# A change to a kernel

A Trainium2 kernel in raw Bass. Each change is traced through the code before it is run; then its result is given, and at the end why.

## The inputs

From the reference program:

~~~python
D_MODEL = 1024
BATCH = 1
SEQ = 1024
DEPTH = 1
D_MIX = D_MODEL
N_BRANCH = 3
LRU_HEADS = 4
LRU_BLOCK = D_MIX // LRU_HEADS
LRU_CONV_WIDTH = 4
LRU_C = 8.0
HGRN_HEADS = 8
HGRN_DK = D_MIX // HGRN_HEADS
HGRN_DV = D_MIX // HGRN_HEADS
HGRN_CHUNK = 64
GATE_CLIP = 30.0
CONF_WIDTH = 31
MEM_LEN = 256
XA_HEADS = 4
XA_HEAD_DIM = D_MODEL // XA_HEADS
D_FF = 4 * D_MODEL
EPS = 1e-6
IN_SPLIT_SIZES = (D_MIX, D_MIX,
                  D_MIX, D_MIX, D_MIX, D_MIX,
                  D_MIX, D_MIX,
                  N_BRANCH * D_MODEL)
N_IN = sum(IN_SPLIT_SIZES)
kernel_name = "hybrid_rglru_hgrn2_conformer_block"
~~~

The reference program's inputs, by name, type and shape:

~~~text
x: float32 [1, 1024, 1024]
mem: float32 [1, 256, 1024]
hgrn_lower_bounds: float32 [1, 1024]
norm_pre_mix: float32 [1, 1024]
norm_post_mix: float32 [1, 1024]
w_in: float32 [1, 1024, 11264]
lru_conv_w: float32 [1, 4, 1024]
lru_conv_b: float32 [1, 1024]
lru_wx: float32 [1, 4, 256, 256]
lru_bx: float32 [1, 1024]
lru_wa: float32 [1, 4, 256, 256]
lru_ba: float32 [1, 1024]
lru_lambda: float32 [1, 1024]
hgrn_norm_g: float32 [1, 128]
conf_dw_w: float32 [1, 31, 1024]
conf_dw_b: float32 [1, 1024]
conf_ln_g: float32 [1, 1024]
conf_ln_b: float32 [1, 1024]
w_branch: float32 [1, 3, 1024, 1024]
w_mix_out: float32 [1, 1024, 1024]
norm_pre_xa: float32 [1, 1024]
norm_post_xa: float32 [1, 1024]
mem_norm_g: float32 [1, 1024]
xa_wq: float32 [1, 1024, 1024]
xa_wkv: float32 [1, 1024, 2048]
xa_wo: float32 [1, 1024, 1024]
norm_pre_mlp: float32 [1, 1024]
norm_post_mlp: float32 [1, 1024]
mlp_w1: float32 [1, 1024, 4096]
mlp_w2: float32 [1, 4096, 1024]
~~~

## The kernel

This version passes the check below. Parts that the changes do not touch are left out, as marked.

~~~python
from contextlib import ExitStack
import concourse.bass as bass
from concourse import mybir
F32 = mybir.dt.float32
F32R = mybir.dt.float32r
U8 = mybir.dt.uint8
ACT = mybir.ActivationFunctionType
ALU = mybir.AluOpType
AX_X = mybir.AxisListType.X
P = 128
D = 1024
T = 1024
M = 256
KB = D // P
HALF = T // 2
# ... lines 16 to 21 stand in the diff
CLIP = 30.0
LRU_C = 8.0
DK_SCALE = float(P) ** -0.5
XA_HEADS = 4
XA_SCALE = float(D // XA_HEADS) ** -0.5
MT = M // P
# ... lines 28 to 30 left out
LRU_W = 16
CONF_W = LRU_W + LW
# ... lines 33 to 56 left out
class Steps:
    def __init__(self, eng, sem):
        self.eng, self.sem, self.base, self.k = eng, sem, 0, 0
    def at(self, ins):
        ins.then_inc(self.sem, 1)
        self.k += 1
        return self.base + self.k
    def wait(self, value):
        self.eng.wait_ge(self.sem, value)
    def loop(self, per, start=0):
        self.per, self.start, self.before = per, start, self.base + self.k
    def body(self, i):
        self.base, self.k = self.before + (i - self.start) * self.per, 0
    def end(self, n):
# ... lines 71 to 76 left out
def first(i):
    return type(i) is int and i == 0
def build(nc, xT, memT, wall, lru_gates, params, masks, ident_in, out):
    with ExitStack() as ctx:
        def sem(name):
            return ctx.enter_context(nc.semaphore(name))
        def sems(name, n=2):
            return [sem(f"{name}{i}") for i in range(n)]
        origin = -(-nc.sbuf_base // 64) * 64
        def at(name, offset, shape, dt=F32):
            return nc.alloc_sbuf_tensor_at(name, shape, dt, offset=origin + offset)
        ROW = T * 4
# ... lines 89 to 95 stand in the diff
        WGT = 1472 + 4 * KB * NP + 512 + 64
        w_raw = at("w_raw", WGT, [P, 2, KB, P])
        w_hi = at("w_hi", WGT + 2 * ROW, [P, 2, KB, P], F32R)
        w_lo = at("w_lo", WGT + 4 * ROW, [P, 2, KB, P], F32R)
        w_kv = at("w_kv", WGT + 2 * ROW, [P, 4, KB, P])
        KV_SLOT = (0, 2, 1, 3)
        M0 = N_CONF // 2
        HT = WGT + 6 * ROW
# ... lines 104 to 106 left out
        CONV = HT + 16 * ROW
        PAD = CW - 1
        UB = (T + PAD + 2) * 4
        ub = [at(f"ub{p}", CONV + p * UB, [P, T + PAD]) for p in range(2)]
# ... lines 111 to 116 stand in the diff
        kv_sb = [at(f"kv{i}", CONV + 2 * i * ROW, s, F32R) for i, s in
                 enumerate(([P, KB, M], [P, KB, M], [P, MT, D], [P, MT, D]))]
        macc = [at(f"macc{h}", CONV + h * 4 * ROW, [P, KB, HALF]) for h in range(2)]
        gst = [at(f"gst{i}", ARENA + (18 + i) * ROW, [P, 2, HALF]) for i in range(2)]
        cdev = at("cdev", HT + 8 * ROW, [P, KB, T])
# ... lines 122 to 128 stand in the diff
        k_t = at("k_t", ARENA + 12 * ROW, [P, 2, M])
        m_rt = at("m_rt", ARENA + 12 * ROW + 2 * M * 4, [P, MT])
        m_id = at("m_id", ARENA + 13 * ROW, [P, MT, P])
        mem_sq = at("mem_sq", ARENA + 14 * ROW, [P, KB, M])
        x_acc = at("x_acc", ARENA + 16 * ROW, [P, T])
        x_r = at("x_r", ARENA + 17 * ROW, [P, T])
        m_acc = at("m_acc", ARENA + 18 * ROW, [P, M])
        m_r = at("m_r", ARENA + 18 * ROW + 1024, [P, M])
# ... lines 137 to 147 left out
        lg_lo = at("lg_lo", L + 8 * ROW, [P, 2, 2, 2 * P], F32R)
        lgx = at("lgx", L + 9 * ROW, [P, 2, T])
        lga = at("lga", L + 11 * ROW, [P, 2, T])
        lsq = at("lsq", L + 13 * ROW, [P, 2, T])
# ... lines 152 to 163 stand in the diff
        hg["oc"] = at("hg_oc", CONV + 2 * UB + ROW, [P, T])
        hg["rt"] = at("hg_rt", CONV + 2 * UB + 2 * ROW, [P, T])
        yb_hi = [at(f"yb_hi{s}", ARENA + s * 8 * ROW, [P, KB, HALF], F32R) for s in range(2)]
        yb_lo = [at(f"yb_lo{s}", ARENA + s * 8 * ROW + 4 * ROW, [P, KB, HALF], F32R) for s in range(2)]
        yst = [at(f"yst{i}", ARENA + (16 + i) * ROW, [P, 2, HALF]) for i in range(2)]
        nt = [at(f"nt{i}", ARENA + (17 - i) * ROW, [P, 2, HALF]) for i in range(2)]
        xs_mix = at("xs_mix", ARENA + 8 * ROW, [P, 4, 2, HALF])
# ... lines 171 to 183 left out
        ps = [ctx.enter_context(nc.psum_tensor(f"ps{u}", [P, T], F32)) for u in range(2)]
        xa = ctx.enter_context(nc.psum_tensor("xa", [P, T], F32))
        xb = ctx.enter_context(nc.psum_tensor("xb", [P, T], F32))
# ... lines 187 to 211 left out
        def one(d, t):
            return d[bass.ds(t, 1)].rearrange("t p n -> p (t n)")
        par_in, ident_loaded, mask_in, mem_in = sem("par_in"), sem("ident_loaded"), sem("mask_in"), sems("mem_in")
# ... lines 215 to 221 left out
        evac = sems("evac")
# ... lines 223 to 230 left out
        conv_done, conv_stored, glu_stored, glu_loaded = sem("conv_done"), sem("conv_stored"), sem("glu_stored"), sems("glu_loaded")
# ... lines 232 to 235 left out
        hsig, hsigq, hsigg, diag_done, lv_ready, lv_done, lv_free = (
            sem(s) for s in ("hsig", "hsigq", "hsigg", "diag_done", "lv_ready", "lv_done", "lv_free"))
        vtr_done, vtok_done, kr_ready, ktr_done, krt_done, ds_done, state_ready = (
            sem(s) for s in ("vtr_done", "vtok_done", "kr_ready", "ktr_done", "krt_done", "ds_done", "state_ready"))
        out_done, osq_done, oc_done, hstat_done, hrt_done, hy_ready, hy_stored, hy_free = (
            sem(s) for s in ("out_done", "osq_done", "oc_done", "hstat_done", "hrt_done", "hy_ready", "hy_stored", "hy_free"))
# ... lines 242 to 254 left out
        q_hi_done, kv_loaded = sem("q_hi_done"), sem("kv_loaded")
        sc_done, nmax_ready, exp_done, p_ready, tr_done, pt_hi_done, pt_split, pv_done, o_hi_done, o_split = (
            sem(s) for s in ("sc_done", "nmax_ready", "exp_done", "p_ready", "tr_done", "pt_hi_done", "pt_split",
# ... lines 258 to 263 stand in the diff
            def mm3(out, wh, wl, xh, xl, start, stop):
                nc.tensor.matmul(out, wh, xh, start=start, stop=False)
                nc.tensor.matmul(out, wh, xl, start=False, stop=False)
# ... lines 267 to 270 left out
            def product(u, out, hi, lo, cols=slice(None)):
                for k in range(KB):
                    mm = mm3(out, w_hi[:, u, k], w_lo[:, u, k], hi[:, k, cols], lo[:, k, cols], k == 0, k == KB - 1)
                return mm
# ... lines 275 to 281 left out
            def half_pair(m, r, hi, lo, between=None):
                for u in range(2):
# ... lines 284 to 287 left out
                    product(u, half_bank(u, r), hi, lo).then_inc(mm_done, 1)
# ... lines 289 to 292 left out
            def keys_tile(n):
                slot = KV_SLOT[n % 4]
                pe.wait_ge(kvw_loaded[slot], 16 * (n // 4 + 1))
                if n >= 4:
                    pe.wait_ge(evac[n % 2], n // 2 - 1)
                for k in range(KB):
                    if n == 0 and k % 4 == 0:
                        pe.wait_ge(mem_scaled, k // 4 + 1)
                    mm = nc.tensor.matmul(key_bank(n), w_kv[:, slot, k], mem_g[:, k], start=k == 0, stop=k == KB - 1)
                mm.then_inc(mm_done, 1)
            def values_tile(n):
                slot, group, pair = KV_SLOT[n % 4], (n - KB) // 4, n % 4
                pe.wait_ge(kvw_loaded[slot], 16 * (n // 4 + 1))
                for mt in range(MT):
                    if n == KB:
                        pe.wait_ge(evac[mt], KB // 2)
                    for k in range(2):
                        mm = nc.tensor.matmul(ps[mt][:, group * HALF:(group + 1) * HALF],
# ... lines 311 to 313 left out
                mm.then_inc(mm_done, 1)
            keys_tile(0)
            pe.wait_ge(mem_acc_done, 1)
            nc.tensor.matmul(xa[:, 0:M], ones[:], m_acc[:], start=True, stop=True).then_inc(mem_stat, 1)
# ... lines 318 to 320 left out
            for n in range(2):
                cols = slice(n * HALF, (n + 1) * HALF)
                mm = nc.tensor.matmul(xb[:, cols], ones[:], x_acc[:, cols], start=True, stop=True)
            mm.then_inc(x_stat, 1)
# ... lines 325 to 330 left out
            with pe.Fori(0, KB // 2) as b:
# ... lines 332 to 338 left out
                for p in range(2):
                    for g, acc in enumerate((xa, xb)):
                        if p:
                            pe.wait_ge(lgate_done, 4 * b + g + 1)
                        for n in range(2):
                            cols = slice(n * HALF, (n + 1) * HALF)
                            for k in range(2):
                                w = slice(p * P, (p + 1) * P)
                                mm = mm3(acc[:, cols], lg_hi[:, g, k, w], lg_lo[:, g, k, w],
# ... lines 348 to 353 stand in the diff
                return mm
# ... lines 355 to 385 stand in the diff
                    cols = slice(n * HALF, (n + 1) * HALF)
                    mm = nc.tensor.matmul(xa[:, cols], ones[:], hg["osq"][:, cols], start=True, stop=True)
                mm.then_inc(hstat_done, 1)
            def tiles_beside_tail(m, h):
                take(m, 0)
                half_of(0, 0)
                level(h - 1, LEVELS)
# ... lines 393 to 400 left out
            for h in runs(pe, KB):
# ... lines 402 to 410 left out
                if not first(h):
                    pe.wait_ge(oc_done, h)
                per_chunk(NCH, lambda c, ch: nc.tensor.matmul(
                    xb[:, ch], hg["k"][:, ch], hg["q"][:, ch], start=True, stop=True)).then_inc(diag_done, 1)
# ... lines 415 to 427 left out
                per_chunk(NCH, lambda c, ch: nc.tensor.transpose(xa[:, ch], hg["vt"][:, ch], ident[:])).then_inc(vtr_done, 1)
# ... lines 429 to 432 left out
            def all_tokens_sum(acc, ready, count, done):
                pe.wait_ge(ready, count)
                for n in range(2):
                    cols = slice(n * HALF, (n + 1) * HALF)
                    mm = nc.tensor.matmul(xa[:, cols], ones[:], acc[:, cols], start=True, stop=True)
# ... lines 438 to 472 left out
            def scores(h, hd):
                for st in range(ST):
# ... lines 475 to 477 left out
                    bank = xb[:, (c % 2) * HALF:(c % 2) * HALF + M]
                    rows = slice(st * P, (st + 1) * P)
                    for k in range(2):
                        t = 2 * hd + k
                        mm = mm3(bank, yb_hi[h][:, t, rows], yb_lo[h][:, t, rows], kh[:, t], kl[:, t], k == 0, k == 1)
                    mm.then_inc(sc_done, 1)
            def probs_turn(h, hd):
                i = h * XA_HEADS + hd
                pe.wait_ge(p_ready, ST * (i + 1))
                for mt in range(MT):
                    for st in range(ST):
                        at0 = mt * HALF + st * P
                        mm = nc.tensor.transpose(xa[:, at0:at0 + P], prob[i % 2][:, st, mt * P:(mt + 1) * P], ident[:])
                mm.then_inc(tr_done, 1)
            def values(h, hd):
# ... lines 493 to 499 left out
                for dt in range(2):
                    t = 2 * hd + dt
                    for mt in range(MT):
                        w = slice(t * P, (t + 1) * P)
                        mm = mm3(spare[dt], vh[:, mt, w], vl[:, mt, w], pt_hi[:, mt], pt_lo[:, mt], mt == 0, mt == MT - 1)
# ... lines 505 to 535 left out
        def _(dve):
            v = nc.vector
            s = Steps(dve, dve_step)
            def done(ins):
                s.wait(s.at(ins))
# ... lines 541 to 547 left out
            def add(out, a, b):
                return v.tensor_tensor(out, a, b, ALU.add)
            def mul(out, a, b):
                return v.tensor_tensor(out, a, b, ALU.mult)
# ... lines 552 to 563 left out
            for i in range(2):
                dve.wait_ge(mem_in[i], 16)
                rows = slice(4 * i, 4 * i + 4)
                v.tensor_tensor(mem_g[:, rows], mem[:, rows],
                                der[:, NEG + NEG_GAINS.index(G_MEM), rows].rearrange("p (k o) -> p k o", o=1).to_broadcast([P, 4, M]),
                                ALU.mult).then_inc(mem_scaled, 1)
            dve.wait_ge(mem_sq_done, 2)
            v.tensor_reduce(m_acc[:], mem_sq[:].rearrange("p k m -> p m k"), AX_X, ALU.add).then_inc(mem_acc_done, 1)
            dve.wait_ge(mem_rt, 1)
            done(newton(m_r[:], m_acc[:], xa[:, 0:M], 1.0 / D))
            def token_scales():
                dve.wait_ge(ident_loaded, 16)
                for mt in range(MT):
                    done(mul(m_id[:, mt], m_r[:, mt * P:(mt + 1) * P], ident[:]))
                v.tensor_reduce(m_rt[:], m_id[:], AX_X, ALU.add).then_inc(mem_normed, 1)
                for gain in NEG_GAINS[1:]:
                    done(negated(gain))
# ... lines 581 to 588 stand in the diff
                done(sub(LB, TM, TM))
                affine(LB1, LB, -1.0, 1.0)
                done(v.tensor_scalar(TZ, TW, 2.0, None, ALU.add))
                done(v.reciprocal(TZ, TZ))
                done(mul(TZ, TW, TZ))
                done(mul(TZ2, TZ, TZ))
                done(v.tensor_scalar(TP, TZ2, 1.0 / 15.0, None, ALU.mult))
# ... lines 596 to 601 left out
            def keys_scaled(n):
# ... lines 603 to 606 left out
                mul(k_t[:, n % 2], key_bank(n), m_r[:]).then_inc(k_scaled, 1)
# ... lines 608 to 610 left out
            def square_sums(k):
                dve.wait_ge(xsq_done, k + 1)
                if k == 0:
                    ins = v.tensor_copy(x_acc[:], xsq[:, 0])
                else:
                    dve.wait_ge(xacc_done, k)
                    ins = add(x_acc[:], x_acc[:], xsq[:, k % 2])
                ins.then_inc(xacc_done, 1)
# ... lines 619 to 649 left out
            def conv_taps(src, c, taps, base):
                for j in taps:
                    w = pc(c, CONF_W + j)
                    acc = cacc[j % 2][:]
                    if j == CW - 1:
                        s.wait(base + j - 1)
                        ins = v.scalar_tensor_tensor(cout[:], src[:, j:j + T], w, acc, ALU.mult, ALU.add)
                    elif j >= 2:
                        s.wait(base + j - 1)
                        ins = v.scalar_tensor_tensor(acc, src[:, j:j + T], w, acc, ALU.mult, ALU.add)
                    elif j == 0:
                        ins = affine(acc, src[:, 0:T], w, pc(c, CONF_B))
                    else:
                        ins = v.tensor_scalar(acc, src[:, j:j + T], w, None, ALU.mult)
# ... lines 664 to 684 left out
            for i in runs(dve, KB // 2 - 1):
# ... lines 686 to 695 left out
                last = conv_taps(ub[0], 2 * i, range(16, CW), base)
# ... lines 697 to 704 left out
            with dve.Fori(0, KB // 2) as b:
# ... lines 706 to 710 left out
                for p in range(2):
# ... lines 712 to 714 left out
                    for j in range(1, LW):
                        ins = v.scalar_tensor_tensor(lxc[:, p], lxb[p][:, j:j + T], pc(c, LRU_W + j), lxc[:, p], ALU.mult, ALU.add)
                        if j < LW - 1:
                            done(ins)
                    ins.then_inc(xc_ready, 1)
# ... lines 720 to 723 left out
                for p in range(2):
                    dve.wait_ge(lgate_done, 4 * b + 2 * p + 2)
                    ca = der[:, 2, bass.ds(2 * b + p, 1)]
                    v.tensor_scalar(lga[:, p], lga[:, p], ca, -1e-6, ALU.mult, ALU.min).then_inc(la_ready, 1)
                    gated.append(s.at(mul(lgx[:, p], lgx[:, p], lxc[:, p])))
                for p in range(2):
                    dve.wait_ge(ldec_done, 2 * b + p + 1)
                    v.scalar_tensor_tensor(ltanh[:, p], lsq[:, p], 1.0, ltanh[:, p], ALU.add, ALU.mult).then_inc(lm_ready, 1)
                for p in range(2):
                    dve.wait_ge(lmult_done, 2 * b + p + 1)
                    s.wait(gated[p])
                    done(mul(lgx[:, p], lgx[:, p], lsq[:, p]))
                    s.wait(s.at(v.tensor_tensor_scan(lga[:, p], ldec[:, p], lgx[:, p], 0.0, ALU.mult, ALU.add)))
# ... lines 737 to 773 stand in the diff
                if first(h):
                    w = pc(c, CONF_W + i)
                    if i == 0:
                        dve.wait_ge(glu_loaded[0], 16)
                        s.at(affine(late[0][:], ub[1][:, 0:T], w, pc(c, CONF_B)))
                    else:
                        s.at(v.tensor_scalar(late[1][:], ub[1][:, 1:1 + T], w, None, ALU.mult))
                    return
                if i < 2:
                    s.wait(s.base)
                else:
                    s.wait(late_step[i - 2])
                acc = late[i % 2][:]
                j = 4 * h - 2 + i
                late_step[i] = s.at(v.scalar_tensor_tensor(acc, ub[1][:, bass.ds(j, T)], par[:, c, bass.ds(CONF_W + j, 1)], acc,
                                                           ALU.mult, ALU.add))
            late_step = {}
            def states(h):
                dve.wait_ge(ylru_stored, 16 * KB // 2)
                dve.wait_ge(ds_done, h)
# ... lines 794 to 801 stand in the diff
            def gated_output(h, m):
                dve.wait_ge(evac[1], m)
                dve.wait_ge(oc_done, h)
                return s.at(v.scalar_tensor_tensor(gg[:], gg[:], -1.0, hg["oc"][:], ALU.mult, ALU.mult))
            def normed_output(h, gated):
                dve.wait_ge(hrt_done, h)
                done(newton(hg["rt"][:], hg["nw"][:], xa[:], 1.0 / P))
                s.wait(gated)
                mul(gg[:], gg[:], hg["rt"][:]).then_inc(hy_ready, 1)
            def head(h):
                m = N_HG // 2 + 2 * h
                if not first(h):
                    scores_out(h - 1, LEVELS)
# ... lines 815 to 825 stand in the diff
                lb, lb1 = (der[:, i, bass.ds(h, 1)] for i in (0, 1))
                dve.wait_ge(hsig, 2 * h + 2)
# ... lines 828 to 840 stand in the diff
                dve.wait_ge(ylru_stored, 16 * KB // 2)
                queries(h, 2, last)
                if not first(h):
                    normed_output(h, gated)
                dve.wait_ge(diag_done, h + 1)
                v.tensor_tensor(hg["attn"][:].rearrange("p (n c) -> p n c", c=CHUNK), xb[:].rearrange("p (n c) -> p n c", c=CHUNK),
                                ident[:].rearrange("p (o c) -> p o c", o=1).to_broadcast([P, NCH, CHUNK]), ALU.mult).then_inc(lv_free, 1)
                dve.wait_ge(lv_free, (LEVELS + 1) * h + 1)
# ... lines 849 to 855 stand in the diff
                dve.wait_ge(hy_free, h + 1)
                v.scalar_tensor_tensor(gg[:], ps[1][:], pc(h, HG_G), sp_[:], ALU.mult, ALU.mult).then_inc(evac[1], 1)
                s.wait(widen(h, LEVELS))
                mul(hg["kr"][:], k[:], b[:]).then_inc(kr_ready, 1)
                scores_out(h, LEVELS - 1)
# ... lines 861 to 867 stand in the diff
            s.end(KB)
            scores_out(KB - 1, LEVELS)
            states(KB)
            last = s.base + s.k
            s.wait(last)
            c = KB - 2
            last = s.at(v.scalar_tensor_tensor(late[0][:], ub[1][:, CW - 1:CW - 1 + T], pc(c, CONF_W + CW - 1), late[0][:],
                                               ALU.mult, ALU.add))
# ... lines 876 to 878 left out
            def centred(p):
# ... lines 880 to 884 left out
                for u in range(2):
                    mul(yst[p % 2][:, u], cdev[:, 2 * j + u, cols], crs[:, cols]).then_inc(y_pre, 1)
# ... lines 887 to 892 left out
            for i in range(KB // 2):
                dve.wait_ge(glu_loaded[1 - i % 2], 16 * ((i + 1) // 2) + 16)
                cout_free(i + KB // 2, True)
                last = conv_taps(ub[i % 2], 2 * i + 1, range(CW), s.base + s.k)
# ... lines 897 to 917 left out
            for q in range(24):
# ... lines 919 to 921 left out
                slot = gst[q % 2]
# ... lines 923 to 967 left out
            def residual(c, j):
                h = c % 2
                pair = xx[h][:, 2 * j:2 * j + 2]
                if c < 4:
# ... lines 972 to 974 left out
                    both = rn[h][:].rearrange("p (o n) -> p o n", o=1).to_broadcast([P, 2, HALF])
                    last = s.at(mul(pair, pair, both))
                else:
                    for u in range(2):
                        t = 2 * j + u
                        last = s.at(scaled(xx[h][:, t], xx[h][:, t], par[:, t, G_POST_MLP:G_POST_MLP + 1], rn[h][:]))
# ... lines 981 to 983 left out
            def pre_low(c, j):
                h, gain = c % 2, (G_PRE_XA, G_PRE_MLP)[c // 2]
                hi, lo = ((hx_hi, hx_lo), (yb_hi, yb_lo))[c // 2]
                for u in range(2):
                    t = 2 * j + u
                    dve.wait_ge(hn_hi_done, KB * c + t + 1)
                    ins = v.scalar_tensor_tensor(lo[h][:, t], xx[h][:, t], par[:, t, gain:gain + 1], hi[h][:, t].bitcast(F32),
# ... lines 991 to 1114 left out
            for h in range(2):
                m0 = (N_MLP + h * 2 * FFB * KB) // 2
                for kind, b in MLP_ORDER:
# ... lines 1118 to 1131 left out
                    elif b:
                        wait_sum(m0)
                        for j in range(KB // 2):
# ... lines 1135 to 1138 left out
                            else:
                                done(add(sums[h], sums[h], sqm[:, 0]))
                                ins = add(sums[h] if j < 3 else nacc[h][:], sums[h], sqm[:, 1])
# ... lines 1142 to 1148 left out
        def _(act):
            a = nc.scalar
            s = Steps(act, act_step)
            def done(ins):
                s.wait(s.at(ins))
            def copy(out, x, scale=1.0):
                return a.activation(out, x, ACT.Copy, scale=scale)
# ... lines 1156 to 1197 left out
            def gelu(m, p):
                act.wait_ge(mm_done, 2 * m + p + 3)
                a.activation(lgel[:, p], ps[p][:], ACT.Gelu_apprx_tanh).then_inc(evac[p], 1)
            s.loop(2)
            for b in runs(act, KB // 2):
                s.body(b)
                m = N_LRU // 2 + 2 * b
                for p in range(2):
                    act.wait_ge(mm_done, 2 * m + p + 1)
                    copy(lxb[p][:, LW - 1:], ps[p][:]).then_inc(evac[p], 1)
                if not first(b):
                    act.wait_ge(ylru_ready, 2 * b)
                for p in range(2):
                    act.wait_ge(xc_ready, 2 * b + p + 1)
                    copy(lxc_hi[:, p], lxc[:, p]).then_inc(xc_hi_done, 1)
# ... lines 1213 to 1219 left out
                for p in range(2):
# ... lines 1221 to 1223 left out
                    a.activation(lsq[:, p], ldec[:, p], ACT.Square).then_inc(ldec_done, 1)
# ... lines 1225 to 1228 left out
            s.end(KB // 2)
            def state_keys(h):
                act.wait_ge(ktr_done, h)
                last = (NCH - 1) * CHUNK
                copy(hg["krt"][:, 0:last], xa[:, 0:last]).then_inc(krt_done, 1)
# ... lines 1234 to 1241 stand in the diff
            def head(h):
                m = N_HG // 2 + 2 * h
                if not first(h):
                    state_keys(h)
                act.wait_ge(evac[0], m + 1)
                for out_, sign in ((hg["sp"], 1.0), (hg["sn"], -1.0)):
                    a.activation(out_[:], hg["zc"][:], ACT.Sigmoid, scale=sign).then_inc(hsig, 1)
                if not first(h):
                    output(h)
                act.wait_ge(mm_done, 2 * m + 2)
                a.activation(hg["qs"][:], ps[1][:], ACT.Sigmoid).then_inc(hsigq, 1)
# ... lines 1253 to 1259 stand in the diff
                act.wait_ge(vtr_done, h + 1)
                copy(hg["vtok"][:], xa[:]).then_inc(vtok_done, 1)
            act.wait_ge(glu_stored, 16 * (KB // 2 + 1))
            head(0)
            s.loop(1, start=1)
# ... lines 1265 to 1269 left out
            def branch_high(p):
                idx, j = divmod(p, 4)
                y = yst[p % 2]
                if BR_ORDER[idx][0] == 2:
                    for u in range(2):
                        act.wait_ge(y_pre, KB * BR_ORDER[idx][1] + 2 * j + u + 1)
                        c = 2 * j + u
                        last = s.at(a.activation(y[:, u], y[:, u], ACT.Silu, bias=pc(c, CONF_LB), scale=pc(c, CONF_G)))
                    s.wait(last)
                else:
                    act.wait_ge(y_loaded[p % 2], 16 * (p // 2 + 1))
                copy(yb_hi[idx % 2][:, 2 * j:2 * j + 2], y[:]).then_inc(y_hi_done, 1)
            for i in range(4):
                for r in range(3):
                    for u, buf in enumerate((sigb, gbuf)):
# ... lines 1285 to 1290 left out
                        a.activation(buf[:], ps[u][:], ACT.Sigmoid).then_inc(evac[u], 1)
# ... lines 1292 to 1404 left out
            def exponentials(i):
                if i >= 2:
                    act.wait_ge(tr_done, i - 1)
                for st in range(ST):
                    c = ST * i + st
                    bank = xb[:, (c % 2) * HALF:(c % 2) * HALF + M]
# ... lines 1411 to 1476 left out
        def _(pool):
            nc.gpsimd.memset(small[:, 12:13], 0.0).then_inc(w_high, 1)
            pool.wait_ge(w_high, 1)
            for i in runs(pool, (N_END - N_CONF) // 2):
                m = M0 + i
                for u in range(2):
                    pool.wait_ge(w_loaded[u], 16 * i + 16)
                    pool.wait_ge(mm_done, 2 * m + u - 1 if not first(i) else 2 * m + 2 * u - 2)
                    nc.gpsimd.tensor_tensor(small[:, 13:14], small[:, 12:13], small[:, 12:13], ALU.add)
                    nc.gpsimd.tensor_scalar(w_hi[:, u], w_raw[:, u], 1.0, 1.0, ALU.mult, ALU.mult).then_inc(w_high, 1)
# ... lines 1487 to 1489 left out
        def _(sp):
            def weights(m, u, shift=0):
                if type(m) is not int or m > M0:
                    sp.wait_ge(w_split, 2 * (m - M0) + u - 1)
                sp.dma_start(w_raw[:, u], wall[bass.ds(2 * m + u - shift, 1)].rearrange("o p n -> p (o n)")).then_inc(w_loaded[u], 16)
# ... lines 1495 to 1500 left out
            def kv_weights(n):
                slot = KV_SLOT[n % 4]
                if n >= 4:
                    sp.wait_ge(mm_done, n - 3)
                sp.dma_start(w_kv[:, slot], wall[n:n + 1].rearrange("o p n -> p (o n)")).then_inc(kvw_loaded[slot], 16)
# ... lines 1506 to 1511 left out
            kv_weights(1)
            sp.dma_start(ident[:], ident_in).then_inc(ident_loaded, 16)
            for n in range(2, 4):
# ... lines 1515 to 1521 stand in the diff
                sp.wait_ge(evac[1], N_CONF // 2 + 2 * i)
                sp.dma_start(one(glu_d, i - 1), ub[1][:, PAD:]).then_inc(glu_stored, 16)
                sp.wait_ge(conv_done, i)
                sp.dma_start(one(conv_d, 2 * i - 2), cout[:]).then_inc(conv_stored, 16)
# ... lines 1526 to 1536 left out
            def lru_store(b):
                sp.wait_ge(ylru_ready, 2 * b)
                sp.dma_start(lru_d[bass.ds(2 * b - 2, 2)].rearrange("t p n -> p t n"), lgel[:]).then_inc(ylru_stored, 16)
            for b in runs(sp, KB // 2):
# ... lines 1541 to 1543 left out
                if first(b):
                    sp.wait_ge(evac[1], N_LRU // 2)
                    sp.dma_start(one(glu_d, KB // 2 - 1), ub[1][:, PAD:]).then_inc(glu_stored, 16)
                    sp.wait_ge(glu_stored, 16 * KB // 2)
                    sp.dma_start(one(glu_d, KB // 2), ub[0][:, PAD:]).then_inc(glu_stored, 16)
                else:
                    sp.wait_ge(lg_split, b)
                sp.dma_start(lg_raw[:].rearrange("p g k n -> p (g k n)"), one(lru_gates, b)).then_inc(lg_loaded, 16)
                if not first(b):
                    lru_store(b)
            def hgrn_store(h):
                sp.wait_ge(hy_ready, h)
                sp.dma_start(one(hgrn_d, h - 1), hg["gg"][:]).then_inc(hy_stored, 16)
                sp.wait_ge(hy_stored, 16 * h)
            sp.sem_inc(hy_free, 1)
            for h in runs(sp, KB):
                m = N_HG // 2 + 2 * h
                for q in range(4):
# ... lines 1562 to 1567 stand in the diff
                    hgrn_store(h)
                    sp.sem_inc(hy_free, 1)
            def gate_store(m):
                for u, buf in enumerate((sigb, gbuf)):
                    sp.wait_ge(evac[u], m)
                    sp.dma_start(one(gate_d, 2 * m - 2 + u - N_GATE), buf[:]).then_inc(gate_stored[u], 16)
# ... lines 1574 to 1578 left out
            def odd_conv_store(i):
                sp.wait_ge(conv_done, KB // 2 + i)
                sp.dma_start(one(conv_d, 2 * i - 1), cout[:]).then_inc(conv_stored, 16)
            def load_glu(i):
                sp.dma_start(ub[i % 2][:, PAD:], one(glu_d, i)).then_inc(glu_loaded[1 - i % 2], 16)
            sp.wait_ge(evac[1], N_GATE // 2 - 1)
            load_glu(0)
            for g in range(12):
# ... lines 1587 to 1595 left out
                if g == 2:
                    sp.wait_ge(conv_done, KB // 2)
                    sp.dma_start(one(conv_d, KB - 2), cout[:]).then_inc(conv_stored, 16)
# ... lines 1599 to 1646 left out
def kernel(x, mem, hgrn_lower_bounds, norm_pre_mix, norm_post_mix, w_in, lru_conv_w, lru_conv_b, lru_wx, lru_bx,
# ... lines 1648 to 1677 left out
    params = np.empty((P, KB, NP), f32)
    for j, v in ((G_PRE_MIX, norm_pre_mix), (G_POST_MIX, norm_post_mix), (G_PRE_XA, norm_pre_xa),
                 (G_POST_XA, norm_post_xa), (G_PRE_MLP, norm_pre_mlp), (G_POST_MLP, norm_post_mlp),
                 (G_MEM, mem_norm_g), (HLB, hgrn_lower_bounds), (LRU_B, lru_conv_b), (LRU_BX, lru_bx),
                 (LRU_BA, lru_ba), (LRU_LAM, lru_lambda), (CONF_B, conf_dw_b), (CONF_G, conf_ln_g),
                 (CONF_LB, conf_ln_b)):
        params[:, :, j] = np.asarray(v)[0].reshape(KB, P).T
    params[:, :, HG_G] = np.asarray(hgrn_norm_g)[0][:, None]
# ... lines 1686 to 1692 stand in the diff
    nc = bacc.Bacc("TRN2", target_bir_lowering=False, num_devices=1)
    handles = {k: nc.dram_tensor(k, list(a.shape), F32, kind="ExternalInput").ap()
               for k, a in arrays.items()}
    out = nc.dram_tensor("out", [D, T], F32, kind="ExternalOutput").ap()
    build(nc, *handles.values(), out)
    res = run_bass_kernel_spmd(nc, [arrays], core_ids=[0])
    return np.ascontiguousarray(res.results[0]["out"].T)[None]
~~~

## The check

Each version is built for the chip and then run in the instruction-level simulator with its race detector on. The run must end, and the outputs must be finite and agree with the reference within bounds. A version can fail by a data race, a semaphore race, a deadlock, NaN or inf, wrong values, a read of memory that it has not written, or a refusal by the build. The simulator fills memory that was never written with NaN and refuses most reads of bytes that still belong to an earlier tile.

## Change 1, to the kernel above

~~~diff
--- before.py
+++ after.py
@@ -16,6 +16,7 @@
 CHUNK = 128
 NCH = T // CHUNK
 LEVELS = 7
+TIME_ORDER = (0, 1, 2, 3, 7, 6, 5, 4)
 CW, LW = 31, 4
 FFB = 4
 EPS = 1e-6
@@ -89,7 +90,6 @@
         HROW = HALF * 4
         ident = at("ident", 0, [P, P])
         ones = at("ones", 512, [P, P])
-        lvmask = at("lvmask", 1024, [P, LEVELS, CHUNK // 2], U8)
         par = at("par", 1472, [P, KB, NP])
         der = at("der", 1472 + 4 * KB * NP, [P, 16, KB])
         small = at("small", 1472 + 4 * KB * NP + 512, [P, 16])
@@ -111,6 +111,7 @@
         sigb = at("sigb", CONV + 2 * UB, [P, T])
         cout = at("cout", CONV + 2 * UB + 3 * ROW, [P, T])
         gbuf = at("gbuf", CONV + 2 * UB + 4 * ROW, [P, T])
+        lvmask = at("lvmask", CONV + 2 * UB + 3 * ROW, [P, LEVELS, HALF], U8)
         cmu = at("cmu", CONV + 2 * UB + 5 * ROW, [P, T])
         crs = at("crs", CONV + 2 * UB + 6 * ROW, [P, T])
         ARENA = CONV + 2 * UB + 7 * ROW
@@ -122,7 +123,6 @@
         assert 5 * ROW <= 2 * UB + 3 * ROW
         xx = [at(f"xx{h}", CONV + h * 4 * ROW, [P, KB, HALF]) for h in range(2)]
         sqm = at("sqm", ARENA - ROW, [P, 2, HALF])
-        mask_f = at("mask_f", ARENA + 19 * ROW, [P, LEVELS, CHUNK // 2])
         x_sb = at("x_sb", ARENA, [P, KB, T])
         mem = at("mem", ARENA + 8 * ROW, [P, KB, M])
         mem_g = at("mem_g", ARENA + 10 * ROW, [P, KB, M])
@@ -152,12 +152,13 @@
         lgel = at("lgel", L + 15 * ROW, [P, 2, T])
         TOP = L + 17 * ROW
         assert origin + TOP <= nc.sbuf_usable_end, (origin + TOP, nc.sbuf_usable_end)
-        names = ("zc", "sp", "sn", "f", "b", "k", "q", "qp2", "kp0", "kp1", "vt", "vtok", "gg", "attn",
+        names = ("zc", "sp", "sn", "f", "b", "k", "q", "qp2", "kp", "kp2", "vt", "vtok", "gg", "attn",
                  "kr", "krt", "qpf", "state", "osq")
         hg = {}
         for i, name in enumerate(names):
             hg[name] = at(f"hg_{name}", ARENA + i * ROW, [P, T])
         hqp = [at(f"hg_qp{i}", ARENA + (7, 19)[i // 2] * ROW + i % 2 * HROW, [P, HALF]) for i in range(4)]
+        hkp = [at(f"hg_kp{i}", ARENA + (8 + i // 2) * ROW + i % 2 * HROW, [P, HALF]) for i in range(3)]
         hg["qs"] = at("hg_qs", CONV, [P, T])
         hg["nw"] = at("hg_nw", CONV + 2 * UB + 6 * ROW, [P, T])
         assert ROW <= UB
@@ -258,6 +259,11 @@
                              "pv_done", "o_hi_done", "o_split"))
         ffsq_done, ff_hi_done, ff_split, ysq_done = (sem(s) for s in ("ffsq_done", "ff_hi_done", "ff_split", "ysq_done"))
         out_stored = sem("out_stored")
+        def pairs(x, at0, step, n, skip, c, one=1):
+            x = x[:]
+            return bass.AP(x.tensor, x.offset + at0, [x.ap[0], [step, 2], [skip, n], [one, c]])
+        def turned(x, n):
+            return x[:, 0:HALF] if n == 0 else x[:, HALF:T][:, ::-1]
         block = ctx.enter_context(nc.Block())
         @block.tensor
         def _(pe):
@@ -348,6 +354,11 @@
                                          lxc_hi[:, k, cols], lxc_lo[:, k, cols], k == 0, k == 1)
                         mm.then_inc(lmm_done, 1)
                 half_of(1, 1).then_inc(mm_done, 1)
+            def in_order(n, product):
+                for i in range(n):
+                    c = TIME_ORDER[i]
+                    mm = product(slice(i * CHUNK, (i + 1) * CHUNK), slice(c * CHUNK, (c + 1) * CHUNK))
+                return mm
             def per_chunk(n, product):
                 for c in range(n):
                     mm = product(c, slice(c * CHUNK, (c + 1) * CHUNK))
@@ -355,31 +366,30 @@
             def level(h, l):
                 pe.wait_ge(lv_ready, LEVELS * h + l)
                 pe.wait_ge(lv_free, (LEVELS + 1) * h + max(l - 1, 1))
-                keys = hg["k"] if l == 1 else hg[f"kp{l % 2}"]
-                for c in range(NCH):
+                for c in range(NCH // 2):
                     w = CHUNK // 2
-                    at0 = (l % 2) * HALF + c * w
-                    mm = nc.tensor.matmul(xb[:, at0:at0 + w], keys[:, c * CHUNK:(c + 1) * CHUNK],
-                                          hqp[l % 4][:, c * w:(c + 1) * w], start=True, stop=True)
+                    mm = nc.tensor.matmul(pairs(xb, (l % 2) * HALF + c * w, HALF // 2, 1, w, w)[:, :, 0],
+                                          hkp[l % 3][:, c * CHUNK:(c + 1) * CHUNK],
+                                          pairs(hqp[l % 4], c * w, HALF // 2, 1, w, w)[:, :, 0], start=True, stop=True)
                 mm.then_inc(lv_done, 1)
             def keys_turn(h):
                 pe.wait_ge(kr_ready, h)
                 pe.wait_ge(vtok_done, h)
-                per_chunk(NCH - 1, lambda c, ch: nc.tensor.transpose(xa[:, ch], hg["kr"][:, ch], ident[:])).then_inc(ktr_done, 1)
+                in_order(NCH - 1, lambda slot, ch: nc.tensor.transpose(xa[:, slot], hg["kr"][:, ch], ident[:])).then_inc(ktr_done, 1)
             def chunk_states(h):
                 pe.wait_ge(krt_done, h)
-                per_chunk(NCH - 1, lambda c, ch: nc.tensor.matmul(
-                    xa[:, ch], hg["krt"][:, ch], hg["vtok"][:, ch], start=True, stop=True)).then_inc(ds_done, 1)
+                in_order(NCH - 1, lambda slot, ch: nc.tensor.matmul(
+                    xa[:, slot], hg["krt"][:, slot], hg["vtok"][:, ch], start=True, stop=True)).then_inc(ds_done, 1)
             def head_output(h):
                 pe.wait_ge(lv_free, (LEVELS + 1) * h)
                 pe.wait_ge(state_ready, h)
-                def product(c, ch):
-                    mm = nc.tensor.matmul(xb[:, ch], hg["vtok"][:, ch], hg["attn"][:, ch], start=True, stop=c == 0)
-                    if c:
-                        before = slice((c - 1) * CHUNK, c * CHUNK)
+                def product(slot, ch):
+                    mm = nc.tensor.matmul(xb[:, ch], hg["vtok"][:, ch], hg["attn"][:, ch], start=True, stop=slot.start == 0)
+                    if slot.start:
+                        before = slice(slot.start - CHUNK, slot.start)
                         mm = nc.tensor.matmul(xb[:, ch], hg["state"][:, before], hg["qpf"][:, ch], start=False, stop=True)
                     return mm
-                per_chunk(NCH, product).then_inc(out_done, 1)
+                in_order(NCH, product).then_inc(out_done, 1)
             def head_stat(h):
                 pe.wait_ge(osq_done, h)
                 for n in range(2):
@@ -581,8 +591,6 @@
             def derived():
                 LB, LB1, CA, TE, TW, TZ, TZ2, TP, TM, TR = (der[:, i] for i in range(10))
                 sub(TM, par[:, :, HLB], par[:, :, HLB]).then_inc(consts_ready, 1)
-                dve.wait_ge(mask_in, 16)
-                v.tensor_copy(lvmask[:], mask_f[:])
                 dve.wait_ge(exps_ready, 1)
                 done(v.reciprocal(TR, TE))
                 done(mul(TM, TE, TR))
@@ -737,37 +745,40 @@
                     dve.wait_ge(evac[p], m + 2)
                     mul(lgel[:, p], lga[:, p], lgel[:, p]).then_inc(ylru_ready, 1)
             s.end(KB // 2)
-            def sides(t, c):
-                both = t[:].rearrange("p (n two c) -> p n two c", two=2, c=c)
-                return both[:, :, 0], both[:, :, 1]
-            def all_blocks(x, c):
-                return x.to_broadcast([P, HALF // c, c])
+            def left(x, c):
+                return pairs(x, 0, HALF + c, HALF // 2 // c, 2 * c, c)
+            def right(x, c):
+                return pairs(x, c, HALF - c, HALF // 2 // c, 2 * c, c)
+            def left_end(x, c):
+                return pairs(x, c - 1, HALF + 1, HALF // 2 // c, 2 * c, c, 0)
+            def right_end(x, c):
+                return pairs(x, 2 * c - 1, HALF + 1 - 2 * c, HALF // 2 // c, 2 * c, c, 0)
+            def packed(x, c):
+                return pairs(x, 0, HALF // 2, HALF // 2 // c, c, c)
+            def merged(x, c):
+                return pairs(x, 0, c, HALF // 2 // c, 2 * c, c)
             zc, sp_, sn, f, b, k, q, gg = (hg[x] for x in ("zc", "sp", "sn", "f", "b", "k", "q", "gg"))
             def queries(h, l, last):
                 c = 2 ** (l - 1)
                 s.wait(last)
                 if l > 1:
-                    mul(sides(hg[f"kp{l % 2}"], c)[0], sides(k, c)[0], sides(b, c)[0])
-                mul(hqp[l % 4][:].rearrange("p (n c) -> p n c", c=c), sides(q, c)[1], sides(f, c)[1]).then_inc(lv_ready, 1)
+                    mul(merged(hkp[l % 3], c), left(k, c), left(b, c))
+                mul(packed(hqp[l % 4], c), right(q, c), right(f, c)).then_inc(lv_ready, 1)
             def widen(h, l):
                 c = 2 ** (l - 1)
-                bl, _ = sides(b, c)
-                fl, fr = sides(f, c)
                 dve.wait_ge(lv_ready, LEVELS * h + l)
                 if l == 1:
-                    done(v.tensor_copy(bl, fr))
+                    done(v.tensor_copy(left(b, c), right(f, c)))
                 else:
-                    done(mul(bl, bl, all_blocks(fr[:, :, c - 1:c], c)))
-                return s.at(mul(fr, fr, all_blocks(fl[:, :, c - 1:c], c)))
+                    done(mul(left(b, c), left(b, c), right_end(f, c)))
+                return s.at(mul(right(f, c), right(f, c), left_end(f, c)))
             def scores_out(h, l):
                 c = 2 ** (l - 1)
                 dve.wait_ge(lv_done, LEVELS * h + l)
                 dve.wait_ge(lv_free, (LEVELS + 1) * h + l)
                 v.memset(small[:, 14:15], 0.0)
-                chunks = hg["attn"][:].rearrange("p (ch n two c) -> p ch n two c", ch=NCH, two=2, c=c)
-                mask = lvmask[:, l - 1].rearrange("p (o n c) -> p o n c", o=1, c=c).to_broadcast([P, NCH, CHUNK // 2 // c, c])
-                bank = xb[:, (l % 2) * HALF:(l % 2 + 1) * HALF].rearrange("p (ch n c) -> p ch n c", ch=NCH, c=c)
-                v.copy_predicated(chunks[:, :, :, 1], mask, bank).then_inc(lv_free, 1)
+                bank = xb[:, (l % 2) * HALF:(l % 2 + 1) * HALF]
+                v.copy_predicated(right(hg["attn"], c), packed(lvmask[:, l - 1], c), packed(bank, c)).then_inc(lv_free, 1)
             late = (sigb, gbuf)
             def late_tap(h, i):
                 c = KB - 2
@@ -794,8 +805,9 @@
                 done(v.tensor_copy(hg["state"][:, 0:CHUNK], xa[:, 0:CHUNK]))
                 for c in range(1, NCH - 1):
                     ch = slice(c * CHUNK, (c + 1) * CHUNK)
+                    end = TIME_ORDER[c] * CHUNK + (CHUNK - 1 if c < NCH // 2 else 0)
                     ins = v.scalar_tensor_tensor(hg["state"][:, ch], hg["state"][:, (c - 1) * CHUNK:c * CHUNK],
-                                                 f[:, (c + 1) * CHUNK - 1:(c + 1) * CHUNK], xa[:, ch], ALU.mult, ALU.add)
+                                                 f[:, end:end + 1], xa[:, ch], ALU.mult, ALU.add)
                     if c < NCH - 2:
                         done(ins)
                 ins.then_inc(state_ready, 1)
@@ -815,11 +827,12 @@
                 for i in range(2):
                     late_tap(h, i)
                 dve.wait_ge(mm_done, 2 * m + 1)
-                v.tensor_scalar(zc[:], ps[0][:], CLIP, -CLIP, ALU.min, ALU.max).then_inc(evac[0], 1)
+                for n in range(2):
+                    ins = v.tensor_scalar(zc[:, n * HALF:(n + 1) * HALF], turned(ps[0], n), CLIP, -CLIP, ALU.min, ALU.max)
+                ins.then_inc(evac[0], 1)
                 if first(h):
-                    for t in ("b", "kp0", "kp1"):
-                        last = s.at(v.memset(hg[t][:], 1.0))
-                    s.wait(last)
+                    dve.wait_ge(mask_in, 16)
+                    s.wait(s.at(v.memset(b[:], 1.0)))
                 else:
                     states(h)
                     dve.wait_ge(state_ready, h)
@@ -828,13 +841,17 @@
                 done(v.scalar_tensor_tensor(f[:], sn[:], lb, sp_[:], ALU.mult, ALU.add))
                 s.at(v.tensor_scalar(f[:], f[:], 1.0, None, ALU.min))
                 s.at(v.tensor_scalar(k[:], sn[:], lb1, 0.0, ALU.mult, ALU.max))
-                last = s.at(v.memset(sides(b, 1)[1], 1.0))
+                s.at(v.tensor_scalar(merged(hkp[1], 1), left(sn, 1), lb1, 0.0, ALU.mult, ALU.max))
+                last = s.at(v.memset(right(b, 1), 1.0))
                 if not first(h):
                     for i in range(2, 4):
                         late_tap(h, i)
                     gated = gated_output(h, m)
                 dve.wait_ge(hsigq, h + 1)
-                v.scalar_tensor_tensor(q[:], ps[1][:], DK_SCALE, hg["qs"][:], ALU.mult, ALU.mult).then_inc(evac[1], 1)
+                for n in range(2):
+                    ins = v.scalar_tensor_tensor(q[:, n * HALF:(n + 1) * HALF], turned(ps[1], n), DK_SCALE, turned(hg["qs"], n),
+                                                 ALU.mult, ALU.mult)
+                ins.then_inc(evac[1], 1)
                 dve.wait_ge(evac[1], m + 1)
                 queries(h, 1, last)
                 last = widen(h, 1)
@@ -849,7 +866,7 @@
                 for l in range(2, LEVELS):
                     last = widen(h, l)
                     if l > 2:
-                        dve.wait_ge(lv_done, LEVELS * h + l - 1)
+                        dve.wait_ge(lv_done, LEVELS * h + l - 2)
                     queries(h, l + 1, last)
                     scores_out(h, l - 1)
                 dve.wait_ge(hsigg, h + 1)
@@ -861,7 +878,7 @@
                 s.at(mul(hg["qpf"][:], q[:], f[:]))
             dve.wait_ge(ylru_ready, KB)
             head(0)
-            s.loop(32, start=1)
+            s.loop(33, start=1)
             with dve.Fori(1, KB) as h:
                 s.body(h)
                 head(h)
@@ -1234,8 +1251,12 @@
             def output(h):
                 act.wait_ge(ylru_stored, 16 * KB // 2)
                 act.wait_ge(out_done, h)
-                a.activation(hg["osq"][:], xb[:], ACT.Square).then_inc(osq_done, 1)
-                copy(hg["oc"][:], xb[:]).then_inc(oc_done, 1)
+                for n in range(2):
+                    ins = a.activation(hg["osq"][:, n * HALF:(n + 1) * HALF], turned(xb, n), ACT.Square)
+                ins.then_inc(osq_done, 1)
+                for n in range(2):
+                    ins = copy(hg["oc"][:, n * HALF:(n + 1) * HALF], turned(xb, n))
+                ins.then_inc(oc_done, 1)
             def output_norm(h):
                 act.wait_ge(hstat_done, h)
                 rsqrt(hg["rt"][:], hg["nw"][:], xa[:], 1.0 / P).then_inc(hrt_done, 1)
@@ -1253,7 +1274,9 @@
                 if not first(h):
                     output_norm(h)
                 act.wait_ge(mm_done, 2 * m + 3)
-                copy(hg["vt"][:], ps[0][:]).then_inc(evac[0], 1)
+                for n in range(2):
+                    ins = copy(hg["vt"][:, n * HALF:(n + 1) * HALF], turned(ps[0], n))
+                ins.then_inc(evac[0], 1)
                 act.wait_ge(lv_ready, LEVELS * h + 1)
                 act.wait_ge(mm_done, 2 * m + 4)
                 a.activation(hg["sp"][:], ps[1][:], ACT.Sigmoid).then_inc(hsigg, 1)
@@ -1515,7 +1538,6 @@
                 kv_weights(n)
             for i in range(2):
                 sp.dma_start(x_sb[:, 4 * i:4 * i + 4], xT[i * HALF:(i + 1) * HALF].rearrange("(k p) n -> p k n", p=P)).then_inc(x_in[i], 16)
-            sp.dma_start(mask_f[:], masks).then_inc(mask_in, 16)
             for n in range(4, 2 * KB):
                 kv_weights(n)
             def conf_store(i):
@@ -1562,6 +1584,8 @@
                     weights_of(m, q)
                 if first(h):
                     lru_store(KB // 2)
+                    sp.wait_ge(conv_stored, 16 * (KB // 2 - 1))
+                    sp.dma_start(lvmask[:].rearrange("p l n -> p (l n)").bitcast(F32), masks).then_inc(mask_in, 16)
                     sp.wait_ge(glu_stored, 16 * (KB // 2 + 1))
                     sp.dma_start(ub[1][:, PAD:], one(glu_d, KB // 2)).then_inc(glu_loaded[0], 16)
                 else:
@@ -1686,7 +1710,9 @@
     params[:, :, LRU_W:CONF_W] = np.asarray(lru_conv_w)[0].reshape(LW, KB, P).transpose(2, 1, 0)
     params[:, :, CONF_W:] = np.asarray(conf_dw_w)[0].reshape(CW, KB, P).transpose(2, 1, 0)
     j, r = np.arange(CHUNK)[:, None], np.arange(CHUNK // 2)[None]
-    masks = np.stack([(j // (2 * c) == r // c) & (j % (2 * c) < c) for c in (2 ** l for l in range(LEVELS))], 1).astype(f32)
+    masks = np.stack([np.stack([(j // (2 * c) == r // c) & ((j % (2 * c) < c) == first) for first in (True, False)], 1)
+                      for c in (2 ** l for l in range(LEVELS))], 1)
+    masks = np.repeat(masks[:, :, :, None], NCH // 2, 3).astype(np.uint8).reshape(P, -1).view(f32)
     arrays = dict(xT=np.ascontiguousarray(np.asarray(x)[0].T), memT=np.ascontiguousarray(np.asarray(mem)[0].T),
                   wall=np.ascontiguousarray(wall), lru_gates=np.ascontiguousarray(gates), params=params,
                   masks=np.ascontiguousarray(masks), ident_in=np.eye(P, dtype=f32))
~~~

### Trace

1. The hunks in order.
- `TIME_ORDER` is new.
- `lvmask` moves from offset 1024 to `CONV + 2*UB + 3*ROW` (the bytes of `cout`) and grows to [P,7,512] U8.
- `mask_f` goes.
- `kp0/kp1` are replaced by `hkp[0..2]`, half rows in rows 8 and 9.
- `pairs` and `turned` are new.
- PE: `in_order`, `level` with 4 matmuls, and `keys_turn`, `chunk_states`, `head_output` in time order.
- DVE: the mask copy goes; new views `left`, `right`, ends, `packed`, `merged`; `queries`, `widen`, `scores_out`, state decay column, `zc` and `q` in two parts, a `hkp[1]` write, `lv_done` wait one lower, loop 32→33.
- ACT: `osq`, `oc`, `vt` in two parts.
- SP: mask DMA moves to head 0.
- Host: masks become bytes viewed as f32.

2. Is the layout consistent? `turned(x,1)` puts time 1023-i at position 512+i. Position chunk 4 holds time chunk 7, and chunk 7 holds time chunk 4. `TIME_ORDER[4..7]` = 7,6,5,4, which matches.

3. Views, with c=1, 4 and 64.
- `left` covers 0+2cn in the first half and 512+c+2cn in the second. In the second half the earlier time is the higher position, so this is right.
- `right` covers c+2cn and 512+2cn.
- `left_end` is c-1 and 512+c, the latest time of the left side in each half.
- `right_end` is 2c-1 and 512.
- At c=64 there are 4 blocks of 128 per half, and the largest index is 1023. Nothing leaves the row.
- All patterns have three free dims, and 3-D patterns are what a tensor_tensor takes.

4. Are all columns of `hkp` written before PE reads them, now that the memsets are gone? `merged(x,c)` = [c,2],[2c,256/c],[1,c]. Its first member fills 0..c-1 of every 2c and its second fills c..2c-1. For c=1 that is even then odd columns, for c=64 it is 0..63 and 64..127 of each of 4 blocks. All 512 columns are filled. Level 1 is filled by `merged(hkp[1], 1), left(sn, 1), lb1`, the same formula as `k`.

5. `level` products. The key columns of chunk c are the left sides of position chunks c and c+4, each at its own row within the chunk. The queries read `c*w` and `256+c*w`, 64 each. The output is at `(l%2)*512 + c*64` and +256; c=3 ends at 511, inside one bank. `[:, :, 0]` drops the count-1 dim and leaves [P,2,64] on both sides. Each matmul is start and stop, so clearing the bank's bits harms no open group. A row from the wrong half is garbage and needs the mask.

6. Mask. The inner stack is [128,2,64] and the outer [128,7,2,64]. The repeat gives [128,7,2,4,64], then 3584 bytes or 896 f32 per partition. For the first half the condition is j%(2c)<c, for the second its negation, both with j//(2c)==r//c. `packed(lvmask[:, l-1], c)` and `packed(bank, c)` use the same order as `right(hg["attn"], c)`. They agree, and the source is only read through the U8 view.

7. Slot reuse. Levels 1..7 use `hkp` slots 1,2,0,1,2,0,1. With `l=3`, `queries(h,4)` writes slot 1 after `lv_done >= 7h+1`, which is level 1. With `l=6`, level 7 writes slot 1 after 7h+4. With `l=2`, level 3 writes slot 0, last read by level 6 of the previous head. The opening `scores_out(h-1, LEVELS)` waited 7h, which covers that and also the new write of slot 1. `hqp` has four slots, so level l+1 follows level l-3, which is covered too. Thus the weaker wait is sufficient.

8. Ordering of the new DVE write. It precedes `last = s.at(v.memset(right(b, 1), 1.0))`, and `queries(h,1,last)` waits on `last` before the product that raises `lv_ready`. The write has one `s.at`, so a looped head grows by one: 32+1=33. The two dropped memsets are in `first(h)` only, outside the loop. The halves of `zc` and `q` take no step, and the base stays aligned.

9. Does an increment on only the second half cover the first? The Trainium skill's PSUM page gives VectorE and ScalarE queues as strict FIFO, and the increment is attached to the last engine instruction. The halves write disjoint columns, so neither reads the other. PE waits `evac[0]` before reusing `ps[0]`.

10. Reversed operands. `turned(ps[1], n)` and `turned(hg["qs"], n)` have element step -1. The VectorE page admits step ±1, and the 1× mode takes odd strides. Whether the builder's slice accepts `::-1` is in no printed line; this remains a small risk. Only one tensor input of the `q` instruction is in PSUM.

11. States. `keys_turn` writes time slots 0..6 from position chunks 0,1,2,3,7,6,5. ACT copies columns 0..895. `chunk_states` pairs `krt` slot with `vtok` position chunk; both have position rows, so the contraction matches. Decay at c=4 is column 7*128+0=896, the latest time of time chunk 4; at c=3 it is 511. At c=6 it is 640. All are chunk-end products after widening to level 7.

12. `head_output`. Slot 0 has one matmul with stop. Slot 4 is position chunk 7 with `state[:, 384:512]`, and slot 7 is position 4 with columns 768..895, all written. Each start is followed at once by its own accumulate, so the bank clear hurts nothing. The ACT reads turn `osq` and `oc` back to natural time, where `gg` and `xa` statistics stand.

13. Mask placement. 3584 bytes fit under 4096, leaving `gbuf` at +4 ROW untouched. `oc` is at +1, `rt` +2, `nw` +6, `sigb` +0. Is `cout` live? Stores of conv 0,2,4 are three, and `conv_stored` 48 waits for all of them before the DMA. The next `cout` write follows the heads: after `scores_out(KB - 1, LEVELS)`, the DVE waits on later steps. The odd taps also come after. Other users of those bytes in omitted lines cannot be judged.

14. Can SP block? DVE head 0 waits `glu_loaded[0]` in `late_tap`, and that DMA stands after the mask DMA on SP. The only new SP wait is `conv_stored` 48, raised by DMAs already issued. DVE then waits `mask_in` 16, raised by one DMA before the glu one. There is no cycle. The removed early `mask_in` wait leaves no orphan, since its DMA moved along with it.

15. Weighing. No fault follows from the printed lines. The riskiest new access is the mask in the bytes of `cout`; `sp.wait_ge(conv_stored, 16 * (KB // 2 - 1))` closes it on one side and `dve.wait_ge(mask_in, 16)` on the other. The leftover doubt is the builder's handling of negative slices and the omitted buffers. The forecast is a pass.

Verdict before the run: it passes the check (chance of passing: 86 in 100).

### Result

The version passed the check. It also gave the right result on a Trainium2 chip.

## Why change 1 passed

A near version read memory that it had not written, or went out of bounds:

~~~text
RuntimeError: Attempt to read data for sbuf tensor lvmask_66 (id: 23) accessed memory that's potentially conflicting with
  - lvmask_in_67 (line 88, 
~~~

From that version to this one:

~~~diff
--- before.py
+++ after.py
@@ -113,5 +113,4 @@
         gbuf = at("gbuf", CONV + 2 * UB + 4 * ROW, [P, T])
         lvmask = at("lvmask", CONV + 2 * UB + 3 * ROW, [P, LEVELS, HALF], U8)
-        lvmask_in = at("lvmask_in", CONV + 2 * UB + 3 * ROW, [P, LEVELS * HALF // 4])
         cmu = at("cmu", CONV + 2 * UB + 5 * ROW, [P, T])
         crs = at("crs", CONV + 2 * UB + 6 * ROW, [P, T])
@@ -1587,5 +1586,5 @@
                     lru_store(KB // 2)
                     sp.wait_ge(conv_stored, 16 * (KB // 2 - 1))
-                    sp.dma_start(lvmask_in[:], masks).then_inc(mask_in, 16)
+                    sp.dma_start(lvmask[:].rearrange("p l n -> p (l n)").bitcast(F32), masks).then_inc(mask_in, 16)
                     sp.wait_ge(glu_stored, 16 * (KB // 2 + 1))
                     sp.dma_start(ub[1][:, PAD:], one(glu_d, KB // 2)).then_inc(glu_loaded[0], 16)
~~~

The place that could most easily break is the mask, now DMAed straight to its U8 bytes. `cout` owned those bytes until its three stores before the heads (it takes them again after the heads), and DVE reads them in `packed(lvmask[:, l-1], c)`.

Three printed lines keep it right. `sp.wait_ge(conv_stored, 16 * (KB // 2 - 1))`, 48, holds the DMA behind three `cout` stores. `dve.wait_ge(mask_in, 16)` holds the reads behind the full DMA. The DMA writes through `lvmask[:].rearrange("p l n -> p (l n)").bitcast(F32)`, so writer and reader share one tensor: 7 × 512 = 3584 bytes, 896 float32 words, exactly the host array.

The near version had the same offset, size and both waits. It wrote through a second tensor, `lvmask_in`, over the same bytes. Its message refuses the read of `lvmask` as potentially conflicting with `lvmask_in`. The differing lines are only the declaration and the DMA destination, so the name under which the bytes were written decides.

The rule comes from the check's description (the simulator refuses most reads of bytes that still belong to an earlier tile) and from the message, which is cut off. With equal bytes and both waits, the near version would likely be harmless on a chip; its chip run is not run.

The trace in hindsight. The forecast was right. Steps 6, 7, 13 and 14 carried it: mask order, slot reuse, bytes and waits. Recounted: slots 1,2,0,1,2,0,1, waits 7h+1 and 7h+4, decay columns 511, 896 and 640, 3584 bytes and 48 all hold.

The real closing fact was only grazed. Step 6 says "the source is only read through the U8 view", and step 15 closes the risk with the two waits. The near version had both waits and still failed; the DMA's destination under the name `lvmask` was never tested.

Step 9's `evac[0]` wait on PE, and in part steps 13 and 14 on `cout` users and the store count, rested on left-out lines. The pass settles step 10's doubt about `::-1` in the builder, and the chip run gave the right result too.

To carry over. When a DMA fills a buffer with packed bytes that are later read in another dtype, check that write and read go through the same tensor, by a bitcast view, and not through two tensors placed on the same bytes; correct waits alone do not satisfy this simulator.
